# A change to a kernel

A Trainium2 kernel in raw Bass. Each change is traced through the code before it is run; then its result is given, and at the end why.

## The inputs

From the reference program:

~~~python
D_MODEL = 1024
BATCH = 1
SEQ = 256
DEPTH = 2
HEAD_DIM = 64
HGRN_WIDTH = D_MODEL // 4
HGRN_HEADS = HGRN_WIDTH // HEAD_DIM
HGRN_KEY_DIM = HEAD_DIM
HGRN_VAL_DIM = HEAD_DIM
HGRN_KEY_WIDTH = HGRN_HEADS * HGRN_KEY_DIM
HGRN_CHUNK = 64
ATTN_WIDTH = 3 * D_MODEL // 8
ATTN_HEADS = ATTN_WIDTH // HEAD_DIM
DILATED_PAIRS = ((128, 1), (512, 4), (2048, 16))
ATTN_BLOCK = 128
NUM_BUCKETS = 32
MAX_DISTANCE = 2048
SSM_WIDTH = D_MODEL - HGRN_WIDTH - ATTN_WIDTH
SSM_HEADS = SSM_WIDTH // HEAD_DIM
SSM_GROUPS = 2
SSM_STATE = 128
SSM_CONV = 4
SSM_CHUNK = 64
SSM_CONV_CH = SSM_WIDTH + 2 * SSM_GROUPS * SSM_STATE
MIX_WIDTH = HGRN_WIDTH + ATTN_WIDTH + SSM_WIDTH
IN_SIZES = (HGRN_KEY_WIDTH, HGRN_KEY_WIDTH, HGRN_WIDTH, HGRN_WIDTH, ATTN_WIDTH, ATTN_WIDTH, ATTN_WIDTH, SSM_WIDTH, SSM_CONV_CH, SSM_HEADS)
IN_COLS = 2 * HGRN_KEY_WIDTH + 2 * HGRN_WIDTH + 3 * ATTN_WIDTH + SSM_WIDTH + SSM_CONV_CH + SSM_HEADS
PEER_HEADS = 8
PEER_NKEYS = 128
PEER_DKEY = 128
def setup_inputs(seed=0):
    out = dict(first_inputs(seed))
    for name, value in second_inputs(seed + 1).items():
        if name != "x":
            out[name + "_2"] = value
    return out
def setup_inputs(seed=0):
    import zlib
    import numpy as np
    out = dict(_drawn_inputs(seed))
    spreads = {}
    factors = {'hgrn_norm_w': 6.446,
     'q_norm_w': 8.0,
     'k_norm_w': 8.0,
     'rel_bias': 3.554,
     'ssm_d': 5.503,
     'ssm_norm_w': 3.073,
     'ffn_norm_w': 8.0,
     'peer_w_query': 2.682,
     'peer_sub_keys': 2.692,
     'peer_down': 2.978,
     'peer_up': 2.681,
     'norm_mix_2': 4.598,
     'norm_ffn_2': 2.954,
     'norm_final_2': 8.21,
     'rg_conv_b_2': 3.059,
     'rg_b_a_2': 29.031,
     'rg_b_x_2': 22.028,
     'nsa_b_gate_2': 64.0,
     'nsa_pe_k_2': 64.0,
     'nsa_pe_v_2': 64.0}
    for name, (base, spread) in spreads.items():
        noise = np.random.default_rng([zlib.crc32(name.encode()), seed]).standard_normal(out[name].shape)
        drawn = base * np.exp(spread * noise) if base else spread * noise
        out[name] = jnp.asarray(drawn.astype(out[name].dtype))
    for name, factor in factors.items():
        out[name] = (out[name] * factor).astype(out[name].dtype)
    return out
~~~

## The kernel

This version passes the check below. Parts that the changes do not touch are left out, as marked.

~~~python
from contextlib import ExitStack
import numpy as np
import concourse.bass as bass
from concourse import mybir
F32 = mybir.dt.float32
U32 = mybir.dt.uint32
U8 = mybir.dt.uint8
ALU = mybir.AluOpType
ACT = mybir.ActivationFunctionType
AX = mybir.AxisListType
P = 128
T = 256
TT = T // P
D = 1024
KD = D // P
DEPTH = 2
HD = 64
SLOT = KD * 512
SLOTS = 3
EPS = 1e-6
U_I, U_G, U_Q, U_K, U_V, U_Z = 0, 256, 512, 896, 1280, 1664
IN_ORDER = (0, 5, 6, 1, 2, 3, 4)
AH = 6
SH = 6
SG = 2
PH = 8
TOPK = 16
NKEYS = 128
HYBRID_BLOCKS = 11
NSA_BLOCKS = 9
RG_BLOCKS_N = 7
STEPS_MLP = 32
RING = 4
NEG = -1.0e30
NUM_BUCKETS = 32
MAX_DISTANCE = 2048
NH = 16
NG = 4
NC = 15
ROWS = 64 * 3 + 384 + 6
COLS = 8 + 8 + 28 + 7 + 1
DT_TOK = 152
GT0, GT1, GT2 = 192, 160, 152
HALF = NKEYS // 2
GROUP = 4
GROUPS = DT_TOK // GROUP
TILES0, TILES1, TILES2 = 64, 32, 8
TILES = TILES0 + TILES1 + TILES2
GBUF = 4
CUT = tuple(HALF + 3 + 31 * n // 20 for n in range(GROUPS))
LATE_TILES = range(HALF, NKEYS, 2)
ROUTE_ORDER = (1, 0)
ROUTE_TILES = (1, 1, 1, 1, 2, 2)
EARLY_PAIR_AT = (28, 31, 35, 39, 41, 43, 46, 49, 56, 58, 59, 61, 62)
EXP_AT = (15, 48)
WIDE, NARROW = 4, 4
CANDS = WIDE * TOPK + (TOPK - WIDE) * NARROW
CHOICE_AT = 57
# ... lines 59 to 64 stand in the diff
    return SLOT_ORDER[section][b % SLOTS]
def loads_until(section, b):
# ... lines 67 to 72 stand in the diff
    return (i + 2 * layer) % RING
def gated_before(s):
    return GROUP * sum(c < s for c in CUT)
def parts(s):
    g = gated_before(s)
    return (g > 0) + (g < DT_TOK)
def kept(s):
    return 2 + sum(parts(i) for i in range(s + 1)) + sum(c < s - 1 for c in CUT)
def put_by(s):
    return kept(s) + (s - 1 in CUT)
class Chain:
    def __init__(self, eng, sem):
        self.eng, self.sem, self.n = eng, sem, 0
    def add(self, ins):
        self.n += 1
        ins.then_inc(self.sem, 1)
    def sync(self):
        self.eng.wait_ge(self.sem, self.n)
    def link(self, ins):
        self.add(ins)
        self.sync()
def program(nc, I, out):
    ctx = ExitStack()
    with ctx:
        def sb(n, s, d=F32):
            return ctx.enter_context(nc.sbuf_tensor(n, s, d))
        ring = sb("weight_ring", [P, SLOTS * SLOT])
        X = sb("residual", [P, TT, D])
        HT = sb("hidden_T", [P, KD, T])
        arena = sb("arena", [P, 32768])
        ident = sb("identity", [P, P])
        hmask = sb("level_masks", [P, 8, P], U8)
        causal = sb("causal_T", [P, P])
        anti = sb("anti_identity", [P, P])
        iota = sb("iota_row", [P, P])
        pcols = sb("column_params", [P, DEPTH, COLS])
        prows = sb("row_params", [P, DEPTH, ROWS])
        pdts = sb("dt_params", [SH, DEPTH, 4])
        rcol = sb("rg_params", [P, 80])
        lball = sb("lower_bounds", [P, DEPTH, 2])
        lbs = sb("lower_bound_now", [P, DEPTH, 2, 2])
        subks = sb("sub_keys_T", [P, DEPTH, NKEYS])
        stat = sb("statistics", [P, 256])
        zrow = sb("zeros", [P, T])
        fold = sb("fold_parts", [P, 64 + 32 + 32])
        pick8 = sb("pick_eight", [P, P])
        pack = sb("choice_pack", [P, 2, P])
        picked = sb("choice_by_pair", [P, 2, TILES])
        adot = sb("pair_dots", [P, 8])
        cpair = sb("pair_weights", [P, 8])
        bank = [ctx.enter_context(nc.psum_tensor(f"bank{i}", [P, 512], F32)) for i in range(8)]
        class Places:
            def __init__(self, at=0):
                self.at = at
            def __call__(self, *dims):
                n = int(np.prod(dims))
                v = arena[:, self.at:self.at + n]
                self.at += n
                assert self.at <= 32768, self.at
                if len(dims) == 1:
                    return v
                names = "abcde"[:len(dims)]
                return v.rearrange(f"p ({' '.join(names)}) -> p {' '.join(names)}",
                                   **{c: s for c, s in zip(names[1:], dims[1:])})
        at = Places()
        QC = at(512)
        U = at(TT, 2048)
        XC = at(7, T)
        DT = at(T)
        MIX = at(TT, D)
        TOEP = at(AH, T)
        QK, SQ = at(TT, 12, HD), at(TT, 12, HD)
        QKT = at(6, T)
        PR = at(AH, 384)
        PT = at(AH, 3, P)
        SHARED_AT = at.at
        GE, LC, reset, BC = at(512), at(512), at(512), at(512)
        EX_AT = at.at
        EX = at(8, 512)
        KEY_AT = at.at
# ... lines 153 to 181 left out
        at4 = Places(HALF * DT_TOK)
# ... lines 183 to 245 left out
        stream_names = "step_loaded0 step_loaded1 step_loaded2 step_loaded3 step_used hidden_ready stream_added dve_chain".split()
# ... lines 247 to 258 left out
        S = {n: ctx.enter_context(nc.semaphore(n)) for n in names}
# ... lines 260 to 284 left out
        def _(sp):
# ... lines 286 to 300 left out
            def stream(n, steps, load, ahead=None):
# ... lines 302 to 309 left out
                with sp.Fori(1, steps // RING) as it:
                    for r in range(RING):
                        sp.wait_ge(S["step_used"], it * RING + (r - RING + 1))
                        sp.dma_start(ring[:, r * 2048:(r + 1) * 2048], load(it * RING + r)).then_inc(
                            S[f"step_loaded{r}"], 16)
                if ahead:
                    for b in range(SLOTS):
                        sp.wait_ge(S["step_used"], steps - 2 if b == 0 else steps + 3)
                        block(n + 1, b, ahead)
            def peer(l, load, ahead):
                last_in_slot = {slot_of(l, b): b for b in range(HYBRID_BLOCKS)}
                for i in range(PAIRS):
# ... lines 322 to 324 left out
                    elif i < PAIRS // 2 + RING:
                        sp.wait_ge(S["hidden_ready"], 2 * (i - RING + 1))
                    else:
                        sp.wait_ge(S["step_used"], i - RING + 1 - PAIRS // 2)
                    sp.dma_start(ring[:, r * 2048:(r + 1) * 2048], load(i)).then_inc(S[f"step_loaded{r}"], 16)
                    if i == PAIRS // 2 + 16:
# ... lines 331 to 333 left out
                    if i == PAIRS // 2 + 20:
                        clear(front_names[len(front_names) // 2:])
                sp.wait_ge(S["late_gated"], NKEYS - 1 - CUT[0])
                sp.wait_ge(S["pair_added"], TILES - GBUF)
                for b in range(SLOTS):
                    if b:
                        sp.wait_ge(S["step_used"], PAIRS // 2 - 4 + 2 * b)
# ... lines 341 to 385 left out
        def _(pe):
# ... lines 387 to 442 left out
            def columns(b, tiles=4, small=0, between={}):
                w = blk(b)
                for j in range(tiles + bool(small)):
                    m = P if j < tiles else small
# ... lines 447 to 453 left out
            def stream(steps):
# ... lines 455 to 461 left out
                def down(i, r, first=False, final=False):
                    pe.wait_ge(S["hidden_gated"], i + (r + 1))
                    for o in range(4):
# ... lines 465 to 467 left out
                        if final or o == 3:
                            last.then_inc(S["step_used"], 1)
# ... lines 470 to 484 left out
            def hybrid(l):
# ... lines 486 to 601 left out
                columns(2, tiles=3, small=SH, between={(1, 3): lambda: level(1), (2, 0): lambda: level(2), (2, 3): lambda: level(3),
# ... lines 603 to 689 left out
            def peer(l):
# ... lines 691 to 707 left out
                def back(s):
# ... lines 709 to 715 left out
                    if s % 2:
                        last.then_inc(S["step_used"], 1)
# ... lines 718 to 725 left out
                for s in range(CHOICE_AT, HALF):
                    hidden(s)
                for s in range(HALF, NKEYS):
# ... lines 729 to 748 left out
                pe.wait_ge(S["step_used"], PAIRS // 2)
                pe.sem_inc(S["down_done"], 1)
                pe.wait_ge(S["pair_added"], TILES)
# ... lines 752 to 827 left out
            for half in range(2):
                mm(bank[4][64 * half:64 * half + 64, 0:60], W2[0:64, 0, :], HID[0:64, 0, :, :].rearrange("p a b -> p (a b)"),
                   start=True, stop=True)
            for x in range(4):
                last = mm(bank[5][0:NC, x * HD:(x + 1) * HD], HID[0:64, 1, x // 2, (x % 2) * NC:(x % 2 + 1) * NC], W2[0:64, 1, :],
                          start=True, stop=True)
            last.then_inc(S["cmp_out"], 1)
            pe.wait_ge(S["cmp_copied"], 1)
            def nsa_scores(h):
                g, p0 = h // 4, 64 * (h % 2)
                if h >= 2:
                    pe.wait_ge(S["nsa_biased"], 2 * h - 2)
                q = [Q8[p0:p0 + 64, h // 2, tt * P:(tt + 1) * P] for tt in range(TT)]
                o = bank[2 * h % 4]
                mm(o[:, 0:P], q[0], KS[p0:p0 + 64, g, 0:P], start=True, stop=True)
                mm(o[:, P:384], q[1], KS[p0:p0 + 64, g, 0:T], start=True, stop=True).then_inc(S["nsa_scores"], 1)
                o = bank[2 * h % 4 + 1]
                mm(o[:, 0:NC + P], q[0], KW[p0:p0 + 64, g, 0:NC + P], start=True, stop=True)
                mm(o[:, NC + P:414], q[1], KW[p0:p0 + 64, g, NC:NC + T + NC], start=True, stop=True).then_inc(S["nsa_scores"], 1)
            def nsa_turn(h):
                if h:
                    pe.wait_ge(S["nsa_PT"], h)
                for _ in range(3):
                    mm(bank[4][:, 0:T], ident[:], zrow[:, 0:T], start=True, stop=True)
                pe.wait_ge(S["nsa_probs"], h + 1)
                s = SB[:, h % 3, :].rearrange("p (b n) -> p b n", b=2)
                for br in range(2):
                    for j in range(3):
                        turn(bank[4 + br][:, j * P:(j + 1) * P], s[:, br, j * P:(j + 1) * P])
                    last = turn(bank[4 + br][0:NC, 384:512], s[:, br, 384:399])
                last.then_inc(S["nsa_turned"], 1)
            def nsa_values(h):
                g = h // 4
                x = (g % 2) * 2 + g // 2
                pe.wait_ge(S["nsa_PT"], h + 1)
                if h >= 2:
                    pe.wait_ge(S["nsa_copied"], h - 1)
                o = bank[6 + h % 2][:, 0:390].rearrange("p (n d) -> p n d", n=6)
                for tt in range(TT):
                    for br in range(2):
                        for j in range(tt + 1):
                            mm(o[:, 2 * br + tt, :], PTN[:, h % 2, br * 512 + (tt + j) * P:br * 512 + (tt + j + 1) * P],
                               VS[:, br, j, g, :], start=j == 0, stop=j == tt)
                    last = mm(o[:, 4 + tt, :], PTN[0:NC, h % 2, tt * 512 + 384:tt * 512 + 512], VC[0:NC, x, :], start=True, stop=True)
                last.then_inc(S["nsa_product"], 1)
            pe.wait_ge(zeros_ready, 1)
            nsa_scores(0)
            nsa_scores(1)
            for h in range(NH):
                nsa_turn(h)
                if h:
                    nsa_values(h - 1)
                if h + 2 < NH:
                    nsa_scores(h + 2)
            nsa_values(NH - 1)
            pe.wait_ge(S["mix_part"], 1)
            turn_rows(OA, S["mix_turned"])
            pe.wait_ge(S["mix_T"], 4)
            out_rows(7)
            norm(1)
            pe.wait_ge(S["norm_hidden"], 8)
            stream(STEPS_MLP)
        @block.gpsimd
        def _(pool):
            for l in range(DEPTH):
                pool.wait_ge(S["pack_ready"], 1)
                for h in range(2):
                    pool.dma_start(picked[64 * h:64 * h + 64, :, 0:TILES0],
                                   pack[GT0 - P:P, :, h * TILES0:(h + 1) * TILES0]).then_inc(pack_moved, 16)
                pool.wait_ge(pack_moved, 16 * (22 * l + 2))
                for j in range(TILES):
                    if j == GBUF:
                        for h in range(4):
                            pool.dma_start(picked[32 * h:32 * h + 32, :, TILES0:TILES0 + TILES1],
                                           pack[GT1 - P:GT0 - P, :, h * TILES1:(h + 1) * TILES1]).then_inc(pack_moved, 16)
                    if GBUF < j <= GBUF + 16:
                        h = j - GBUF - 1
                        pool.dma_start(picked[8 * h:8 * h + 8, :, TILES0 + TILES1:TILES],
                                       pack[GT2 - P:GT1 - P, :, h * TILES2:(h + 1) * TILES2]).then_inc(pack_moved, 16)
                    if j == TILES0:
# ... lines 908 to 913 stand in the diff
                section_end(pool, l)
            section_end(pool, DEPTH)
        @block.scalar
        def _(act):
            A = nc.scalar.activation
            def norm(count, added=None):
                for tt in range(TT):
                    if added:
                        act.wait_ge(S[added], 2 * tt + 2)
                    A(JUNK[:, tt, :], X[:, tt, :], ACT.Square, accum_out=SST[:, tt:tt + 1]).then_inc(S["norm_squares"], 1)
                    act.wait_ge(S["norm_mean"], count * TT + tt + 1)
                    A(SST[:, 4 + tt:5 + tt], SST[:, 2 + tt:3 + tt], ACT.Sqrt).then_inc(S["norm_root"], 1)
            def norm_added():
                norm(1, "out_added")
                act.sem_inc(S["proj_out_act"], 2)
            def out_half(b, dst, half=0, **kw):
                act.wait_ge(S["proj_done"], 2 * b + 1 + half)
                A(dst, bank[4 + 2 * (b % 2) + half][:, 0:dst.free_size()], ACT.Copy, **kw).then_inc(S["proj_out_act"], 1)
            act.dma_start(pcols[:], I["cols_h"].rearrange("l p c -> p l c")).then_inc(cols_loaded, 16)
            for l in range(DEPTH):
                act.dma_start(prows[:, l, :], I["rows_h"][l].partition_broadcast(P)).then_inc(params_loaded, 16)
            act.dma_start(pdts[:, :, 0:2], I["dts_h"].rearrange("l h c -> h l c")).then_inc(params_loaded, 16)
            act.dma_start(subks[:], I["subk_h"].rearrange("l p n -> p l n")).then_inc(params_loaded, 16)
            act.dma_start(rcol[:], I["cols_rg"]).then_inc(params_loaded, 16)
            act.wait_ge(first_loaded, 32)
            def hybrid(l):
                pdt = pdts[:, l, :]
                norm(0)
                if l == 0:
                    act.wait_ge(bounds_done, 2)
                    A(lball[:], lball[:], ACT.Exp).then_inc(bounds_exp, 1)
                out_half(0, QC, scale=HD ** -0.5)
                act.wait_ge(S["proj_done"], 2)
                A(GE, bank[5][:], ACT.Exp, scale=-1.0).then_inc(S["gate_exp"], 1)
                act.wait_ge(S["forget_ready"], 1)
                A(LC, LC, ACT.Ln).then_inc(S["log_forget"], 1)
                for lv in range(8):
                    act.wait_ge(S["level_exponent"], lv + 1)
                    A(EX[:, lv, :], EX[:, lv, :], ACT.Exp).then_inc(S["level_decay"], 1)
                out_half(1, XC[:, 0:2, :].rearrange("p a b -> p (a b)"))
                out_half(2, XC[:, 4:6, :].rearrange("p a b -> p (a b)"))
                act.wait_ge(params_loaded, 80)
                A(pdt[:, 2:3], pdt[:, 1:2], ACT.Exp).then_inc(S["a_exp"], 1)
                act.wait_ge(S["dt_bent"], 1)
                A(tmp2[0:SH, :], tmp1[0:SH, :], ACT.Exp).then_inc(S["dt_exp"], 1)
                out_half(3, U[:, 0, 0:512])
                act.wait_ge(S["conv_done"], 1)
                A(XA[:], XV[:], ACT.Silu).then_inc(S["xbc_act"], 1)
                act.wait_ge(S["proj_out_act"], 4)
                act.wait_ge(S["proj_out_dve"], 4)
                A(GS[:], U[:, :, U_G:U_G + 256].rearrange("p t (h v) -> p t h v", v=HD), ACT.Silu).then_inc(S["hgrn_silu"], 1)
                act.wait_ge(S["hgrn_mean"], 1)
                A(HST[:, 8:16], HST[:, 0:8], ACT.Sqrt).then_inc(S["hgrn_root"], 1)
                out_half(4, U[:, 0, 512:1024])
                act.wait_ge(S["decay_exponent"], SH)
                for g in range(SG):
                    A(DEC[:, 3 * g:3 * g + 3, :], DEC[:, 3 * g:3 * g + 3, :], ACT.Exp).then_inc(S["decay_ready"], 1)
                out_half(5, U[:, 0, 1024:1536])
                act.wait_ge(S["qk_mean"], 1)
                A(stat[:, 32:56], stat[:, 0:24], ACT.Sqrt).then_inc(S["qk_root"], 1)
                out_half(6, U[:, 0, 1536:2048])
                act.wait_ge(S["proj_out_act"], 7)
                act.wait_ge(S["proj_out_dve"], 7)
                A(ZS, ZS, ACT.Silu).then_inc(S["z_silu"], 1)
                def probs(h):
                    act.wait_ge(S["att_negmax"], h + 1)
                    for tt in range(TT):
                        A(PR[:, h, tt * P:tt * P + (tt + 1) * P], score_bank(h)[:, tt * P:tt * P + (tt + 1) * P], ACT.Exp,
                          bias=stat[:, 80 + 2 * h + tt:81 + 2 * h + tt],
                          accum_out=stat[:, 96 + 2 * h + tt:97 + 2 * h + tt]).then_inc(S["att_probs"], 1)
                def turned_probs(h):
                    act.wait_ge(S["att_turned"], h + 1)
                    A(PT[:, h, :, :].rearrange("p a b -> p (a b)"), bank[h % 2][:, 0:384], ACT.Copy).then_inc(
                        S["att_PT"], 1)
                for h in range(4):
                    probs(h)
                turned_probs(0)
                act.wait_ge(S["ssm_mean"], 1)
                A(YST[:, 4:8], YST[:, 0:4], ACT.Sqrt).then_inc(S["ssm_root"], 1)
                probs(4)
                turned_probs(1)
                probs(5)
                for h in range(2, AH):
                    turned_probs(h)
                act.wait_ge(S["mix_turned"], 5)
                A(HT[:, 2:5, P:T], bank[1][:, 0:384].rearrange("p (k t) -> p k t", k=3), ACT.Copy).then_inc(S["mix_T"], 1)
                norm_added()
                for b in (9, 10):
                    out_half(b, QT[:, (b - 9) * 4:(b - 9) * 4 + 2, :].rearrange("p a b -> p (a b)"))
                for m in range(8):
                    act.wait_ge(S["key_scores"], m + 1)
                    tt, h0, c = ROUTE_ORDER[m // 4], m // 2 % 2 * 4, m % 2
                    A(S1[tt].rearrange("p (h c) n -> p h c n", c=2)[:, h0:h0 + 4, c, :],
                      bank[tt * 4 + m % 4][:].rearrange("p (h n) -> p h n", h=4), ACT.Copy).then_inc(S["scores_copied"], 1)
                act.wait_ge(S["scores_copied"], 8)
                act.sem_inc(S["hidden_kept"], 2)
                act.wait_ge(S["pair_rows"], 1)
                for q in range(4):
                    A(GX[:, q // 2, (q % 2) * 512:(q % 2 + 1) * 512], bank[4 + q][:], ACT.Copy).then_inc(S["pair_rows"], 1)
                def hidden(s):
                    g = gated_before(s)
                    act.wait_ge(S["hidden_ready"], s + 1)
                    if g:
                        if s - 3 > CUT[0]:
                            act.wait_ge(S["late_gated"], s - 3 - CUT[0])
                        A(LATE[:, s % 3, 0:g], bank[s % 3][:, 0:g], ACT.Gelu_apprx_tanh).then_inc(S["hidden_kept"], 1)
                    if g < DT_TOK:
                        A(HACT[:, s, g:DT_TOK], bank[s % 3][:, g:DT_TOK], ACT.Gelu_apprx_tanh).then_inc(S["hidden_kept"], 1)
                def gates_ahead(n):
                    act.wait_ge(S["gated"], n + 1)
                    A(HACT[:, CUT[n] + 1:NKEYS, GROUP * n:GROUP * (n + 1)],
                      bank[3 + n % 5][:].rearrange("p (t n) -> p n t", t=GROUP)[:, CUT[n] + 1:NKEYS, :], ACT.Copy).then_inc(
                          S["hidden_kept"], 1)
                def weigh_onehots(n):
                    act.wait_ge(S["onehots_equal"], 2 * (n + 1))
                    for j in range(GROUP):
                        A(OH2[:, n % 3, j, :], OH2[:, n % 3, j, :], ACT.Copy,
                          scale=IT[:, 2, GROUP * n + j:GROUP * n + j + 1]).then_inc(S["onehots_ready"], 1)
                def pair(j):
                    act.wait_ge(S["pair_dot"], j + 1)
                    u = j % 6
                    A(cpair[:, u:u + 1], adot[:, u:u + 1], ACT.Gelu_apprx_tanh).then_inc(S["pair_act"], 1)
                    act.wait_ge(S["pair_act"], j + 1)
                    A(cpair[:, u:u + 1], cpair[:, u:u + 1], ACT.Copy, scale=picked[:, 1, j:j + 1]).then_inc(S["pair_weight"], 1)
                j = 0
                for s in range(HALF):
                    if s in EXP_AT:
                        n = EXP_AT.index(s)
                        act.wait_ge(S["gate_bent"], n + 1)
                        A(CAND[:, ROUTE_ORDER[n], :, 0:16], TS[:, ROUTE_ORDER[n], :, :], ACT.Exp).then_inc(S["gate_exp_ready"], 1)
                    if s in EARLY_PAIR_AT:
                        pair(j)
                        j += 1
                    if s == CHOICE_AT:
                        for w in range(3):
                            act.wait_ge(S["choice_turned"], w + 1)
                            A(IT[:, w, :], bank[3 + w][:, 0:DT_TOK], ACT.Copy).then_inc(S["choice_T"], 1)
                    hidden(s)
                act.wait_ge(S["routing_done"], 1)
                for s in range(HALF, NKEYS):
                    hidden(s)
                    for n in range(GROUPS):
                        if CUT[n] == s - 1:
                            gates_ahead(n)
                    if s < HALF + 3:
                        weigh_onehots(s - HALF)
# ... lines 1060 to 1066 stand in the diff
                    if j == LATE_ROWS_PAIR:
                        act.wait_ge(S["pair_rows"], 6)
                        for q in range(2):
                            A(GX[0:TILES2, 0, q * 512:(q + 1) * 512], bank[2 + q][0:TILES2, :], ACT.Copy).then_inc(S["pair_rows"], 1)
                    if j == LATE_ROWS_PAIR + 14:
                        act.wait_ge(S["pair_rows"], 9)
                        for q in range(2):
                            A(GX[:, 0, q * 512:(q + 1) * 512], bank[2 + q][:], ACT.Copy).then_inc(S["pair_rows"], 1)
                    pair(j)
                    j += 1
                act.wait_ge(S["down_done"], 1)
                for q in range(2):
                    A(OT[:, 2 * q:2 * q + 2, :].rearrange("p a b -> p (a b)"), bank[4 + q][:, 0:2 * DT_TOK], ACT.Copy).then_inc(
                        S["down_copied"], 1)
            def stream_act(steps, func):
                with act.Fori(0, steps // RING) as it:
                    for r in range(RING):
                        act.wait_ge(S["hidden_ready"], it * RING + (r + 1))
                        A(act_g[:, r % 2, :], bank[r % 2][:, 0:T], func).then_inc(S["hidden_act"], 1)
            for l in range(DEPTH):
                hybrid(l)
                section_end(act, l)
            norm(0)
            act.wait_ge(S["dt_bent"], 1)
            A(rt[:, 1, :], rt[:, 0, :], ACT.Exp).then_inc(S["dt_exp"], 1)
            act.sem_inc(S["proj_out_act"], 2)
            def gelu_half(b, tiles):
                for half in range(2):
                    act.wait_ge(S["proj_done"], 2 * b + 1 + half)
                    last = A(YG[:, tiles + 2 * half:tiles + 2 * half + 2, :].rearrange("p a b -> p (a b)"),
                             bank[4 + 2 * (b % 2) + half][:], ACT.Gelu_apprx_tanh)
                last.then_inc(S["proj_out_act"], 1)
            gelu_half(2, 0)
            act.wait_ge(S["rg_half"], 1)
            for c in range(KD):
                act.wait_ge(S["rg_gates"], c + 1)
                for g, dst in enumerate((RG_R, RG_I)):
                    A(dst[:, c, :], bank[c % 4][:, g * T:(g + 1) * T], ACT.Sigmoid,
                      bias=rcol[:, 56 + 8 * g + c:57 + 8 * g + c]).then_inc(S["rg_gate_act"], 1)
                act.wait_ge(S["rg_gate_act"], 2 * c + 2)
                A(RG_T[:, c, :], RG_R[:, c, :], ACT.Tanh, scale=rt[:, 7, c:c + 1]).then_inc(S["rg_tanh"], 1)
            act.sem_inc(S["proj_out_act"], 1)
            for q in range(2):
                act.wait_ge(S["rg_root_in"], q + 1)
                A(RG_V[:, 4 * q:4 * q + 4, :], RG_V[:, 4 * q:4 * q + 4, :], ACT.Sqrt).then_inc(S["rg_root"], 1)
            gelu_half(4, 4)
            norm_added()
            stream_act(STEPS_MLP, ACT.Relu)
            section_end(act, DEPTH)
            norm(0)
            for b in range(2):
                out_half(b, Q8[:, 4 * b:4 * b + 2, :].rearrange("p a b -> p (a b)"), scale=HD ** -0.5)
            out_half(2, ZC[:, 0, 0:2, :].rearrange("p a b -> p (a b)"))
            for b in (3, 4):
                act.wait_ge(S["proj_done"], 2 * b + 1)
                A(VS[:, b - 3, :, :, 0:HD].rearrange("p t g d -> p (t g) d"), bank[b - 3][:].rearrange("p (n d) -> p n d", d=HD), ACT.Copy)
                A((KS[:, 0:2, :] if b == 3 else KW[:, 0:2, NC:NC + T]), bank[4 + 2 * (b % 2)][:].rearrange("p (g t) -> p g t", g=2),
                  ACT.Copy).then_inc(S["proj_out_act"], 1)
            act.wait_ge(S["nsa_gates"], 2)
            A(GATE, GATE, ACT.Sigmoid).then_inc(S["gate_exp"], 1)
            act.wait_ge(S["gate_exp"], 1)
            act.sem_inc(S["proj_out_act"], 1)
            act.wait_ge(S["cmp_biased"], 1)
            for w in range(2):
                for half in range(2):
                    x = 2 * w + half
                    A(HID[0:64, w, half, :], bank[x][0:64, 0:30], ACT.Gelu_apprx_tanh, bias=CBIAS[0:64, x:x + 1]).then_inc(S["cmp_act"], 1)
            act.wait_ge(S["cmp_act"], 4)
            act.sem_inc(S["proj_out_act"], 1)
            def nsa_PT(h):
                act.wait_ge(S["nsa_turned"], h + 1)
                if h >= 2:
                    act.wait_ge(S["nsa_product"], h - 1)
                for br in range(2):
                    A(PTN[:, h % 2, br * 512:br * 512 + 384], bank[4 + br][:, 0:384], ACT.Copy)
                    last = A(PTN[0:NC, h % 2, br * 512 + 384:br * 512 + 512], bank[4 + br][0:NC, 384:512], ACT.Copy)
                last.then_inc(S["nsa_PT"], 1)
            for h in range(NH):
                act.wait_ge(S["nsa_negmax"], h + 1)
                s, m = SB[:, h % 3, :], stat[:, 32 + 16 * (h % 3):48 + 16 * (h % 3)]
# ... lines 1147 to 1156 left out
        def _(dve):
# ... lines 1158 to 1212 left out
            def hybrid(l):
# ... lines 1214 to 1463 left out
                def dot(j):
                    n = len(range(j % GBUF, TILES, GBUF)) * l
# ... lines 1466 to 1481 left out
                def tiles(count):
                    nonlocal j
                    for _ in range(count):
                        dot(j)
                        if j:
                            weigh(j - 1)
                        j += 1
# ... lines 1489 to 1525 left out
                    for b in range(PH):
                        add(V.match_replace(cand[:, b, :], TS[:, a, b, 0:8], cand[:, b, :], -3.0e38))
                    sync()
                    tile()
                    for b in range(PH):
                        add(V.max(TS[:, a, b, 8:16], cand[:, b, :]))
                    sync()
                    for b in range(PH):
                        add(V.max_index(pos[:, a, b, 8:16], TS[:, a, b, 8:16], cand[:, b, :]))
                    sync()
                    top, share = SST[:, 8 * a:8 * a + 8], stat[:, 32 + 8 * a:40 + 8 * a]
                    link(V.tensor_copy(top, TS[:, a, :, 0:1].rearrange("p a b -> p (a b)")))
                    V.tensor_tensor(TS[:, a], TS[:, a], bc(top.unsqueeze(2), [P, PH, 16]), ALU.subtract).then_inc(S["gate_bent"], 1)
                    tile()
                    add(V.tensor_single_scalar(PA[:, a].bitcast(U32), pos[:, a], 4, ALU.logical_shift_right))
                    add(V.tensor_single_scalar(PB[:, a].bitcast(U32), pos[:, a], 15, ALU.bitwise_and))
                    sync()
                    add(V.tensor_copy(PAF[:, a], PA[:, a].bitcast(U32)))
                    add(V.tensor_copy(PBF[:, a], PB[:, a].bitcast(U32)))
                    sync()
                    add(V.tensor_scalar(PA[:, a].bitcast(U32), pos[:, a], 2, 3, ALU.logical_shift_right, ALU.bitwise_and))
                    add(V.tensor_scalar(PB[:, a], PAF[:, a], -float(WIDE), 0.0, ALU.add, ALU.max))
                    sync()
                    add(V.tensor_copy(N1[:, a], PA[:, a].bitcast(U32)))
                    add(V.tensor_single_scalar(N2[:, a], PAF[:, a], float(WIDE), ALU.is_ge))
                    add(V.scalar_tensor_tensor(PAF[:, a], PB[:, a], 3.0, PAF[:, a], ALU.mult, ALU.add))
                    sync()
                    link(V.tensor_tensor(N1[:, a], N1[:, a], N2[:, a], ALU.mult))
                    add(V.scalar_tensor_tensor(PBF[:, a], N1[:, a], -4.0, PBF[:, a], ALU.mult, ALU.add))
                    add(V.tensor_tensor(PAF[:, a], PAF[:, a], N1[:, a], ALU.add))
                    sync()
                    iv = I16F[:, a, :, :].rearrange("p (h c) k -> p h c k", c=2)
                    for c, (pf, n) in enumerate(((PAF, N1), (PBF, N2))):
                        link(V.tensor_tensor(EQ[a], bc(iota[:, 0:16].unsqueeze(1).unsqueeze(1), [P, PH, 16, 16]),
                                             bc(pf[:, a].unsqueeze(3), [P, PH, 16, 16]), ALU.is_equal))
                        link(V.tensor_tensor(EQ[a], EQ[a], bc(iv[:, :, c, :].unsqueeze(2), [P, PH, 16, 16]), ALU.mult))
                        done = 3 * ROUTE_ORDER.index(a) + c + 1
                        V.tensor_reduce(n[:, a], EQ[a], AX.X, ALU.add).then_inc(S["choice_ready"], 1)
                        dve.wait_ge(S["choice_ready"], done)
                    dve.wait_ge(S["gate_exp_ready"], ROUTE_ORDER.index(a) + 1)
                    ge = CAND[:, a, :, 0:16]
                    link(V.tensor_reduce(top, ge, AX.X, ALU.add))
                    link(V.reciprocal(share, top))
                    V.tensor_tensor(TS[:, a], ge, bc(share.unsqueeze(2), [P, PH, 16]), ALU.mult).then_inc(S["choice_ready"], 1)
                    dve.wait_ge(S["choice_ready"], 3 * ROUTE_ORDER.index(a) + 3)
                dve.wait_ge(S["scores_copied"], 4)
                route(1, lambda: None)
                link(V.scalar_tensor_tensor(pack[:, 1, :], N1[:, 1, :, :].rearrange("p a b -> p (a b)"), float(NKEYS),
                                            N2[:, 1, :, :].rearrange("p a b -> p (a b)"), ALU.mult, ALU.add))
                link(V.tensor_scalar(pack[:, 0, :].bitcast(U32), pack[:, 1, :], pcol[:, COLS - 1:COLS], None, ALU.add))
                link(V.tensor_copy(pack[:, 1, :], TS[:, 1, :, :].rearrange("p a b -> p (a b)")))
                dve.sem_inc(S["pack_ready"], 1)
                dve.wait_ge(S["scores_copied"], 8)
                dve.wait_ge(S["pair_rows"], 5)
                spots = iter(ROUTE_TILES)
                route(0, lambda: tiles(next(spots)))
                tiles(3)
                dve.wait_ge(S["choice_T"], 3)
                dve.sem_inc(S["routing_done"], 1)
                def onehots(n):
                    if n >= 3:
                        dve.wait_ge(S["gates_product"], n - 2)
                    it = IT[:, :, GROUP * n:GROUP * (n + 1)].unsqueeze(3)
                    V.tensor_tensor(OH1[:, n % 3, :, :], bc(iota[:].unsqueeze(1), [P, GROUP, P]), bc(it[:, 0], [P, GROUP, P]),
                                    ALU.is_equal).then_inc(S["onehots_equal"], 1)
                    V.tensor_tensor(OH2[:, n % 3, :, :], bc(iota[:].unsqueeze(1), [P, GROUP, P]), bc(it[:, 1], [P, GROUP, P]),
                                    ALU.is_equal).then_inc(S["onehots_equal"], 1)
                def keep(n):
                    c = CUT[n] + 1
                    dve.wait_ge(S["gates_product"], n + 1)
                    dve.wait_ge(S["hidden_kept"], kept(CUT[n]))
                    h = HACT[:, 0:c, GROUP * n:GROUP * (n + 1)]
                    V.tensor_tensor(h, h, bank[3 + n % 5][:].rearrange("p (t n) -> p n t", t=GROUP)[:, 0:c, :], ALU.mult).then_inc(
                        S["gated"], 1)
                def late(s):
                    g = gated_before(s)
                    dve.wait_ge(S["hidden_kept"], put_by(s))
                    V.tensor_tensor(HACT[:, s, 0:g], LATE[:, s % 3, 0:g], HACT[:, s, 0:g], ALU.mult).then_inc(S["late_gated"], 1)
                onehots(0)
                tiles(1)
# ... lines 1606 to 1612 stand in the diff
                    for n in range(GROUPS):
                        if CUT[n] == s:
                            keep(n)
                            if n + 3 < GROUPS:
                                onehots(n + 3)
                    if s in LATE_TILES:
                        tiles(1)
                tiles(TILES - j)
                weigh(TILES - 1)
                dve.wait_ge(S["down_done"], 1)
                for q in range(2, 4):
                    V.tensor_copy(OT[:, 2 * q:2 * q + 2, :].rearrange("p a b -> p (a b)"), bank[4 + q][:, 0:2 * DT_TOK]).then_inc(
                        S["down_copied"], 1)
                for tt in range(TT):
                    dve.wait_ge(S["back_turned"], tt + 1)
                    for q in range(2):
                        V.tensor_tensor(X[:, tt, q * 512:(q + 1) * 512], X[:, tt, q * 512:(q + 1) * 512], bank[2 * tt + q][:],
                                        ALU.add).then_inc(S["stream_added"], 1)
            def stream_dve(steps, gated):
                with dve.Fori(0, steps // RING) as it:
                    for r in range(RING):
                        dve.wait_ge(S["hidden_act"], it * RING + (r + 1))
                        g = act_g[:, r % 2, :]
                        V.tensor_tensor(act_c[:, r, :], g, WT[:, bass.ds(it * RING + r, 1), :].rearrange("p a b -> p (a b)") if gated else g,
                                        ALU.mult).then_inc(S["hidden_gated"], 1)
                for o in range(4):
                    dve.wait_ge(S["step_used"], steps + o)
                    tt, c0 = o // 2, (o % 2) * 512
                    V.tensor_tensor(X[:, tt, c0:c0 + 512], X[:, tt, c0:c0 + 512], bank[4 + o][:], ALU.add).then_inc(
                        S["stream_added"], 1)
            for l in range(DEPTH):
                chain.n = 0
                hybrid(l)
                section_end(dve, l)
            chain.n = 0
            lam = rcol[:, 72:80]
            link(V.tensor_scalar(rt[:, 2, :], lam, -1.0, None, ALU.mult))
            V.tensor_tensor(rt[:, 0, :], lam, rt[:, 2, :], ALU.min).then_inc(S["dt_bent"], 1)
            norm(0, rcol[:, 0:8])
            rw = rcol[:, 16:48].rearrange("p (c j) -> p c j", j=4)
            for n in range(4):
                b, half = n // 2, n % 2
                dve.wait_ge(S["proj_done"], n + 1)
                xb = bank[4 + 2 * b + half][:].rearrange("p (c t) -> p c t", c=2)
                for c in range(2):
                    k = 2 * n + c
                    add(V.tensor_scalar(XR[:, k, :], xb[:, c, :], rw[:, k, 3:4], rcol[:, 48 + k:49 + k], ALU.mult, ALU.add))
                sync()
                for j in (1, 2, 3):
                    for c in range(2):
                        k = 2 * n + c
                        add(V.scalar_tensor_tensor(XR[:, k, j:T], xb[:, c, 0:T - j], rw[:, k, 3 - j:4 - j], XR[:, k, j:T],
                                                   ALU.mult, ALU.add))
                    sync()
                dve.sem_inc(S["conv_done"], 1)
                if half:
                    dve.sem_inc(S["proj_out_dve"], 1)
                if n == 1:
                    dve.wait_ge(S["dt_exp"], 1)
                    log1p_exp(rt[:, 2, :], rt[:, 1, :], rt[:, 3, :], rt[:, 4, :], rt[:, 5, :], rt[:, 6, :], rt[:, 0, :])
                    V.tensor_scalar(rt[:, 7, :], rt[:, 0, :], -4.0, None, ALU.mult).then_inc(S["rg_half"], 1)
            dve.sem_inc(S["proj_out_dve"], 3)
            halves = lambda v: [v[:, 4 * q:4 * q + 4, :].rearrange("p a b -> p (a b)") for q in range(2)]
            th, root, a_, i_, x_, rec = (halves(v) for v in (RG_T, RG_V, RG_A, RG_I, XR, RG_R))
            def gated_input(q):
                dve.wait_ge(S["rg_gate_act"], KD * (q + 1))
                add(V.tensor_tensor(i_[q], i_[q], x_[q], ALU.mult))
                dve.wait_ge(S["rg_tanh"], 4 * (q + 1))
                V.tensor_scalar(root[q], th[q], -1.0, 0.0, ALU.mult, ALU.max).then_inc(S["rg_root_in"], 1)
                link(V.tensor_scalar(rec[q], th[q], -1.0, 1.0, ALU.mult, ALU.add))
            def decays(q):
                add(V.scalar_tensor_tensor(a_[q], th[q], 1.0, rec[q], ALU.add, ALU.mult))
                link(V.tensor_tensor(i_[q], i_[q], rec[q], ALU.mult))
            def states(q):
                dve.wait_ge(S["rg_root"], q + 1)
                link(V.scalar_tensor_tensor(i_[q], root[q], 2.0, i_[q], ALU.mult, ALU.mult))
                for c in range(4 * q, 4 * q + 4):
                    add(V.tensor_tensor_scan(RG_V[:, c, :], RG_A[:, c, :], RG_I[:, c, :], 0.0, ALU.mult, ALU.add))
                sync()
                dve.wait_ge(S["proj_out_act"], (3, 5)[q])
# ... lines 1693 to 1881 left out
~~~

## The check

Each version is built for the chip and then run in the instruction-level simulator with its race detector on. The run must end, and the outputs must be finite and agree with the reference within bounds. A version can fail by a data race, a semaphore race, a deadlock, NaN or inf, wrong values, a read of memory that it has not written, or a refusal by the build. The simulator fills memory that was never written with NaN and refuses most reads of bytes that still belong to an earlier tile.

## Change 1, to the kernel above

~~~diff
--- before.py
+++ after.py
@@ -59,6 +59,7 @@
 LATE_ROWS_AT = 48
 LATE_ROWS_PAIR = 70
 PAIRS = NKEYS
+PACED_FROM = 50
 SECTION_BLOCKS = (HYBRID_BLOCKS, HYBRID_BLOCKS, RG_BLOCKS_N, NSA_BLOCKS)
 SLOT_ORDER = ((0, 1, 2), (2, 0, 1), (2, 1, 0), (0, 1, 2))
 def slot_of(section, b):
@@ -67,6 +68,8 @@
     s = slot_of(section, b)
     earlier = sum(slot_of(n, i) == s for n in range(section) for i in range(SECTION_BLOCKS[n]))
     return earlier + b // SLOTS + 1
+def pace(j):
+    return (j - PACED_FROM) * (PAIRS // 2 - 2) // (TILES - PACED_FROM) - 2
 def group_of(j):
     return 0 if j < TILES0 else 1 if j < TILES0 + TILES1 else 2
 def buffer_of(layer, i):
@@ -908,6 +911,8 @@
                         pool.wait_ge(pack_moved, 16 * (22 * l + 22))
                     if j >= GBUF:
                         pool.wait_ge(S["pair_added"], j - GBUF + 1)
+                    if j > PACED_FROM and pace(j) > 0:
+                        pool.wait_ge(S["step_used"], pace(j))
                     pool.indirect_dma_start(PAIR[:, j % GBUF, :], None, I["expert_rows"],
                                             bass.IndirectOffsetOnAxis(ap=picked[:, 0, j:j + 1].bitcast(U32), axis=0)).then_inc(
                                                 pair_loaded[j % GBUF], 16)
@@ -1060,7 +1065,7 @@
                     for n in range(3, GROUPS):
                         if CUT[n - 3] + 2 == s:
                             weigh_onehots(n)
-                    if s < HALF + 2 or s - 2 in LATE_TILES:
+                    if s - 2 in LATE_TILES:
                         pair(j)
                         j += 1
                 while j < TILES:
@@ -1606,7 +1611,6 @@
                 onehots(1)
                 tiles(1)
                 onehots(2)
-                tiles(2)
                 for s in range(HALF, NKEYS):
                     if s > CUT[0]:
                         late(s)
~~~

### Trace

1. The hunks in order.
 - A constant `PACED_FROM = 50`.
 - A function `pace(j)` over `PAIRS` = 128 and `TILES` = 104.
 - On Pool, a wait on `step_used` before gather j into `PAIR[:, j % 4]`.
 - On ACT, `pair(j)` no longer runs at s = 64 and 65 by the first clause, which touches `adot`, `cpair`, `pair_act`, `pair_weight`.
 - On DVE, `tiles(2)` before the late loop goes, which touches `pair_dot`, `pair_added`, PAIR.

2. Values of `pace`. The formula is (j-50)*62//54 - 2. For j = 51 it gives -1, for 52 it gives 0, for 53 it gives 1, for 69 it gives 19, for 83 it gives 35, and for 103 it gives 3286//54 - 2 = 58. Pool waits only from j = 53, with rising targets. All names are module constants defined before any call, so nothing is undefined.

3. Can `step_used` reach 58? PE does `if s % 2: last.then_inc(S["step_used"], 1)` in `back(s)`; 128 keys give 64 increments. The printed `pe.wait_ge(S["step_used"], PAIRS // 2)` needs the same 64. Every target lies below it.

4. DVE tile counts. `ROUTE_TILES` sums to 8, `tiles(3)` makes 11, and the two remaining `tiles(1)` make 13. Before the late loop dots 0..12 and weighs 0..11 are issued; formerly 15 and 14. `LATE_TILES` has 32 members, so the loop reaches dot 44 at s = 126. `tiles(TILES - j)` then runs 59, up to dot 103, and `weigh(TILES - 1)` ends it. The total stays 104.

5. ACT counts. `EARLY_PAIR_AT` has 13 entries, pairs 0..12. In the late loop s = 66, 68, ..., 126 gives 31 pairs, 13..43. `while j < TILES` does 44..103. The total is again 104.

6. Do the two orders still interlock without a cycle?
 - Early: `tiles(3)` needs weigh 9, so ACT's pair 9 at s = 58, after `choice_T` at s = 57, which depends on route results already issued by DVE. Dots 11 and 12 come after `routing_done`; ACT pairs 11 and 12 at s = 61 and 62 wait for them, and DVE needs only pairs 10 and 11 there, neither behind a later dot.
 - First late trip: DVE s = 64 issues dot 13 and weigh 12; ACT did pair 12 at s = 62.
 - s = 66: ACT runs `hidden(66)`, `weigh_onehots(2)` on `onehots(2)`, which is also before the loop on DVE, and pair 13, whose dot came at DVE s = 64. DVE s = 66 issues dot 14 and weigh 13, met by that pair.
 - Middle, s = 96: ACT does pair 28, dotted at DVE s = 94; DVE does dot 29 and weigh 28. Last, s = 126: ACT pair 43, DVE dot 44 and weigh 43.
 The lag matches the deletion of two on both sides. Removing only one of the two deletions would have shifted it.

7. Do `late` or `gates_ahead` meet a new wait? ACT at s = CUT[n]+1 waits `gated`, which DVE issues at s = CUT[n], after its earlier tiles only. DVE's `late(s)` waits for ACT's `hidden(s)`, placed before ACT's pair at s. Two fewer tiles ahead of them remove waits. The six `adot` columns and the four PAIR buffers see no greater distance.

8. Can Pool starve DVE in the late loop? DVE needs at most gather 44 there, and pacing starts at 53. Thus all `late_gated` and `gated` increments come without any `step_used`.

9. Does `back` depend on a paced gather? SP's ring loads for it wait on `step_used` at `i - RING + 1 - PAIRS // 2`, advancing with PE itself. SP's `pair_added` wait at `TILES - GBUF` comes after the load loop. The lines of `back`, PE's 729-748 (probably the late pair rows, `LATE_ROWS_AT`) and SP's 331-333 are left out. If the rows sit at back step 48, 24 increments precede it; ACT reaches j = 70 after gather 69, target 19, which would be met. Nothing printed closes a cycle, and the hidden lines remain the uncertainty.

10. Semaphore race on `step_used`? Only PE increments it in `peer`, and the count is monotone. Could its clear outrun Pool? Gather 103 follows Pool's last wait, dot 103 and `weigh(103)` follow the gather, and PE's `pe.wait_ge(S["pair_added"], TILES)` follows those; Pool also enters `section_end(pool, l)` afterwards. The mid-section `clear` takes `front_names`; `step_used` is listed among `stream_names`.

11. Data: Pool's buffer reuse still has `pool.wait_ge(S["pair_added"], j - GBUF + 1)` and the `pack_moved` waits. Added waits only delay writes. DVE's last tiles still finish before the X additions, after `tiles(TILES - j)`.

12. Forecast: no fault found. The riskiest addition is Pool's wait on `step_used`, closed by the maximum target 58 against 64 increments and by dots up to 44 only inside the late loop. The residual risk is a hang through the unprinted late-row lines. The version should pass.

Verdict before the run: it passes the check (chance of passing: 88 in 100).

### Result

The version passed the check. It also gave the right result on a Trainium2 chip.

## Why change 1 passed

A near version deadlocked:

~~~text
DeadlockException: Deadlock detected!
simulate(): machine quiescent with 56 timeline(s) still parked — deadlock:
  core 0 I-11000: parked on SemWait { wait: SyncWait { sync_type: semaphore, id: 181, ant_name: Some("pair_dot"), wait_mode: sem_ge_imm, wait_value: Some(16), wait_reg: None }, receive_overhead_ns: 8 }
  core 0 I-14313: parked on SemWait { wait: SyncWait { sync_type: semaphore, id: 176, ant_name: Some("hidden_kept"), wait_mode: sem_ge_imm, wait_value: Some(70), wait_reg: None }, receive_overhead_ns: 7 }
[cut]
~~~

From that version to this one:

~~~diff
--- before.py
+++ after.py
@@ -1066,5 +1066,5 @@
                         if CUT[n - 3] + 2 == s:
                             weigh_onehots(n)
-                    if s < HALF + 2 or s - 2 in LATE_TILES:
+                    if s - 2 in LATE_TILES:
                         pair(j)
                         j += 1
~~~

The near version broke the lag between DVE's dots and ACT's pairs. With `tiles(2)` gone, DVE enters the late loop with dots 0..12 issued; dot 13 comes at s = 64, dot 14 at s = 66, dot 15 at s = 68. The line `if s - 2 in LATE_TILES:` gives ACT pair 13 at s = 66 and pair 14 at s = 68, each dotted two trips earlier.

The near version keeps `s < HALF + 2 or`, so ACT runs pair 13 at s = 64, pair 14 at s = 65 and pair 15 at s = 66. `pair(15)` waits for `pair_dot` at 16, the value in the message. That dot lies at DVE's s = 68, behind `keep(0)` at s = 67 = `CUT[0]`. `keep(0)` waits for `kept(67)` = 2 + 68 = 70, the parked `hidden_kept` value; ACT has supplied 2 + 67 = 69, because `hidden(67)` stands behind pair 15. ACT and DVE wait on each other.

The earlier kernel kept the extra clause safely because `tiles(2)` had issued dots 13 and 14, which put dot 15 at DVE's s = 64. The rule comes from the code: on an in-order queue a wait must not stand ahead of an increment that the other queue needs before it can post what that wait is for. The message confirms the two values.

The trace in hindsight. The forecast was right. Step 6 decided it: it paired ACT's late trips with DVE's dots and noted that dropping one of the two deletions shifts the lag. It did not follow that shift to the cycle at `keep(0)`, but its lag and step 7's ordering of `hidden(s)` before the pair are the reasons that hold. Step 9 leaned on left-out lines of `back` and guessed that the rows sit at back step 48; step 10 also assumed what unprinted parts of the sections do with `step_used`. The pass settles the doubt about a hang through the late rows for the simulated run; the reported chip run also gave the right result.

To carry over. When a change moves work off one of two in-order queues that feed each other, recount for each trip which index each queue has issued, and check that the consumer's wait does not precede an increment the producer needs first.
